# A change to a kernel

A Trainium2 kernel in raw Bass. Each change is traced through the code before it is run; then its result is given, and at the end why.

## The inputs

From the reference program:

~~~python
D_MODEL = 1024
BATCH = 1
SEQ = 256
DEPTH = 2
HEAD_DIM = 64
A_HEADS = 8
B_HEADS = 8
M_HEADS = 4
M_HEAD_DIM = 128
BRANCH_WIDTH = 512
N_BRANCH = 3
MOBA_BLOCK = 256
MOBA_TOPK = 3
IDX_HEADS = 8
IDX_DIM = 64
IDX_TOPK_MAX = 256
N_MEM = 256
ROPE_THETA = 500000.0
ROT_FRACTION = 4
Q_BLOCK = 128
RMS_EPS = 1e-6
IN_WIDTHS = (
    BRANCH_WIDTH, BRANCH_WIDTH, BRANCH_WIDTH, BRANCH_WIDTH,
    BRANCH_WIDTH, BRANCH_WIDTH, BRANCH_WIDTH, BRANCH_WIDTH,
    IDX_HEADS * IDX_DIM, IDX_DIM, IDX_HEADS,
    BRANCH_WIDTH, BRANCH_WIDTH,
    N_BRANCH * D_MODEL,
)
IN_COLS = sum(IN_WIDTHS)
GLA_HEADS = 4
GLA_WIDTH = GLA_HEADS * HEAD_DIM
GLA_GATE_RANK = 16
GLA_TAU = 16.0
GLA_CHUNK = 64
RWKV_HEADS = 4
RWKV_WIDTH = RWKV_HEADS * HEAD_DIM
RWKV_DECAY_RANK = 64
RWKV_ICLR_RANK = 64
RWKV_VRES_RANK = 32
RWKV_GATE_RANK = 160
RWKV_GN_EPS = 64e-5
NSA_HEADS = 8
NSA_KV_HEADS = 2
NSA_WIDTH = NSA_HEADS * HEAD_DIM
NSA_KV_WIDTH = NSA_KV_HEADS * HEAD_DIM
NSA_CMP_BLOCK = 32
def setup_inputs(seed=0):
    out = dict(first_inputs(seed))
    for name, value in second_inputs(seed + 1).items():
        if name != "x":
            out[name + "_2"] = value
    return out
def setup_inputs(seed=0):
    import zlib
    import numpy as np
    out = dict(_drawn_inputs(seed))
    spreads = {}
    factors = {'norm_g': 3.803,
     'mem_norm_g': 8.0,
     'final_g': 2.699,
     'gla_w_a2_2': 3.524,
     'gla_b_a_2': 8.0,
     'gla_ln_w_2': 7.358,
     'gla_ln_b_2': 8.0,
     'rwkv_mu_vres_2': 3.957,
     'rwkv_w2_2': 8.0,
     'rwkv_a0_2': 8.0,
     'rwkv_v0_2': 8.0,
     'rwkv_k_k_2': 40.163,
     'rwkv_k_a_2': 6.683,
     'rwkv_ln_w_2': 8.0,
     'rwkv_ln_b_2': 33.752,
     'nsa_pos_k_2': 64.0,
     'nsa_pos_v_2': 47.053}
    for name, (base, spread) in spreads.items():
        noise = np.random.default_rng([zlib.crc32(name.encode()), seed]).standard_normal(out[name].shape)
        drawn = base * np.exp(spread * noise) if base else spread * noise
        out[name] = jnp.asarray(drawn.astype(out[name].dtype))
    for name, factor in factors.items():
        out[name] = (out[name] * factor).astype(out[name].dtype)
    return out
~~~

## The kernel

This version passes the check below. Parts that the changes do not touch are left out, as marked.

~~~python
from contextlib import ExitStack
import numpy as np
import concourse.bass as bass
from concourse import mybir
P = 128
F32 = mybir.dt.float32
F32R = mybir.dt.float32r
ALU = mybir.AluOpType
ACT = mybir.ActivationFunctionType
AX_X = mybir.AxisListType.X
D = 1024
S = 256
NT = S // P
KC = D // P
DEPTH = 2
HALF = 512
BR = 512
HD = 64
# ... lines 19 to 22 left out
AQ, AK, AV, AG, BQ, BK, BV, BG, IQ = [BR * i for i in range(9)]
IK = IQ + 512
IW = IK + 64
MQ = IW + 8
# ... lines 27 to 30 left out
RAW = 3
SPLIT = 4
class Count:
    def __init__(self, ctx, nc, name):
        self.sem = ctx.enter_context(nc.semaphore(name))
        ctx.counts.append(self)
        self.n = 0
        self.base = 0
    def at(self, k):
        return self.sem, self.base + k
    def up(self):
        self.n += 1
        return self.sem, 1
# ... lines 44 to 55 left out
    def done(self, ins, signal=None):
        c = signal or self.chain
        ins.then_inc(c.sem, 1)
        c.n += 1
        self.open[c] = c.n
    def settle(self):
        for c, n in self.open.items():
            self.eng.wait_ge(c.sem, n)
        self.open = {}
class Weights:
    def __init__(self, ctx, nc, chip):
        self.nc, self.chip = nc, chip
        self.items, self.first, self.last = [], {}, {}
# ... lines 69 to 74 left out
    def add(self, layer, steps, sums, plain=()):
# ... lines 76 to 89 left out
    def begin(self, s):
        return self.first[self.layer, s]
# ... lines 92 to 106 left out
    def load(self, sp, stop):
        for i in range(self.loaded, stop):
            src, nk, w, _ = self.items[i]
            if i >= RAW:
                j = i - RAW
                if j in self.kth:
                    sp.wait_ge(self.lo_ready.sem, self.kth[j] + 1)
                else:
                    self.wait_used(sp, j)
            sp.dma_start(self.raw(i)[:, 0:nk, 0:w], src()).then_inc(self.landed[i % RAW].sem, 16)
        self.loaded = max(self.loaded, stop)
    def high(self, act, upto):
        while self.to_split < len(self.items) and self.to_split <= upto:
            i = self.to_split
            self.to_split += 1
            if i not in self.kth:
                continue
            k, (_, nk, w, _) = self.kth[i], self.items[i]
            if k >= SPLIT:
                self.wait_used(act, self.split_items[k - SPLIT])
            self.wait_landed(act, i)
            self.nc.scalar.copy(self.part(i, 0)[:, 0:nk, 0:w], self.raw(i)[:, 0:nk, 0:w]).then_inc(self.hi_ready.sem, 1)
# ... lines 129 to 164 left out
class Banks:
    def __init__(self, ctx, nc, name, aps):
        self.aps = aps
        self.index, self.layer = {}, 0
# ... lines 169 to 174 left out
    def at(self, use, layer=None):
        return self.index[self.layer if layer is None else layer, use]
# ... lines 177 to 191 left out
    def wait_filled(self, eng, use, layer=None):
        eng.wait_ge(self.filled.sem, self.at(use, layer) + 1)
    def read(self, eng, use, layer=None):
        self.wait_filled(eng, use, layer)
        return self.aps[self.at(use, layer) % len(self.aps)]
    def taken(self, eng, use):
        i, n = self.at(use), len(self.aps)
        eng.wait_ge(self.emptied[i % n].sem, i // n + 1)
    def drained(self, eng, use, layer=None):
        i, n = self.at(use, layer), len(self.aps)
        for k in range(max(0, i - n + 1), i + 1):
            eng.wait_ge(self.emptied[k % n].sem, k // n + 1)
    def empty(self, lane, ins, use, layer=None):
        i, n = self.at(use, layer), len(self.aps)
        c = self.emptied[i % n]
        c.n = i // n
        lane.done(ins, c)
# ... lines 209 to 221 left out
class Places:
    def __init__(self, ctx, nc):
        self.ctx, self.nc, self.offset = ctx, nc, {}
    def __call__(self, name, shape):
        self.offset[name] = -(-self.nc.sbuf_base // 32) * 32
        return self.ctx.enter_context(self.nc.sbuf_tensor(name, shape, F32))
    def over(self, name, place, shape, skip=0):
        return self.nc.alloc_sbuf_tensor_at(name, shape, F32R, offset=self.offset[place] + 4 * skip)
class Chip:
    def __init__(self, ctx, nc):
        def sb(name, shape, dtype=F32):
            return ctx.enter_context(nc.sbuf_tensor(name, shape, dtype))
        self.x = sb("x", [P, NT, D])
        self.xT = sb("xT", [P, KC, S], F32R)
        self.raw = sb("raw", [P, RAW, 2, HALF])
# ... lines 237 to 242 stand in the diff
IDX = [("i", t, g) for t in range(NT) for g in range(2)]
ATT = ([("a", t, g) for t in range(NT) for g in range(2)] + [("m", t, 0) for t in range(NT)]
# ... lines 245 to 249 left out
EARLY = [8, 9, 10, 11, 4, 5, 6, 0, 1, 2]
# ... lines 251 to 254 left out
STEPS1 = ([("mem", 0), ("mem", 1)] + [("in", j) for j in EARLY + LATE]
          + [("up", h, n) for h in range(2) for n in range(3)] + [("out", 0), ("out", 1)])
# ... lines 257 to 269 stand in the diff
    parts = []
    for s in STEPS1:
        w = HALF
        if s[0] == "in":
            c0, w = COLS1[s[1]]
            name = "w_in"
        elif s[0] == "up":
            name, c0 = "w_branch", s[1] * HALF
# ... lines 278 to 285 left out
def first_layers(ctx, nc, chip, A, W, PJ, TP, layers=DEPTH):
    with ExitStack() as place:
        sb = Places(place, nc)
        H = sb("H", [P, NT, IN1])
        H_lo = sb.over("H_low", "H", [P, NT, IN1])
        M = sb("M", [P, NT, D])
        M_lo = sb.over("M_low", "M", [P, NT, D])
        QKT = sb("QKT", [P, 5, 4, S])
        ysT = sb.over("ysT", "QKT", [P, 12, S])
        ikT = sb("ikT", [P, S])
        mqT = sb("mqT", [P, 4, S])
        kmT = sb("kmT", [P, 4, S])
        KV = sb("KV", [P, NT, D])
        gv = sb("gv", [P, DEPTH, 2 * KC])
        sm = sb("sm", [P, 2, 4, S])
        PT = sb("PT", [P, 2, NT, 4, P])
        mem_raw = M
        mn_hi = sb.over("mn_high", "sm", [P, KC, S])
        mn_lo = sb.over("mn_low", "PT", [P, KC, S])
# ... lines 305 to 307 left out
        ikd = sb("ikd", [P, NT, P])
        wi = sb("wi", [P, NT, 8])
        m8 = sb("m8", [P, 8])
        st = sb("st", [P, 3, NT])
        mst = sb("mst", [P, 3, NT])
# ... lines 313 to 319 stand in the diff
        n_mixed = COLS1[TAIL_STEPS[0][1]][0] - MIX
        assert len(LATE_PARTS) - TAIL >= 5
        fg = KV[:, 0, :]
        junk = QKT[:, 4, :, :].rearrange("p a s -> p (a s)")
        xg = QKT[:, 0:2, :, :].rearrange("p t a s -> p t (a s)")
# ... lines 325 to 333 stand in the diff
        sc_full, sc_read = Count(ctx, nc, "scores_full"), Count(ctx, nc, "scores_read")
        relu_ok, relu_used = Count(ctx, nc, "relu_ready"), Count(ctx, nc, "relu_used")
# ... lines 336 to 338 left out
        m_ok = Count(ctx, nc, "m_ready")
# ... lines 340 to 347 left out
        def turned(b, n=2):
            return b[:, 0:n * S].rearrange("p (c t) -> p c t", c=n)
        for l in range(layers):
# ... lines 351 to 354 left out
            if True:
                block = Engines(nc)
                @block.sync
                def _(sp):
                    if l == 0:
                        sp.dma_start(chip.ident[:], A["ident"]).then_inc(m_in[0].sem, 16)
                        mem = A["mem"].rearrange("b (t p) d -> p (b t) d", p=P)
                        for i in range(4):
                            d = slice(i * S, (i + 1) * S)
                            sp.dma_start(mem_raw[:, :, d], mem[:, :, d]).then_inc(m_in[i].sem, 16)
                            if i == 0:
# ... lines 366 to 378 stand in the diff
                def _(pe):
                    def turn(use, srcs):
                        b = TP.fill(pe, use)
                        for k, src in enumerate(srcs):
                            ins = pe.transpose(b[:, k * P:(k + 1) * P], src, chip.ident[:])
                        TP.full(ins)
                    def hi_of(T):
                        return lambda k, t: T[:, k, t * P:(t + 1) * P]
                    def step_part(s, n, parts_in=None, tiles=range(NT)):
                        hi, lo = hi_of(hT), lambda k, t: M_lo[:, t, k * P:(k + 1) * P]
                        if s[0] == "mem":
                            if s[1] == 0:
                                pe.wait_ge(mn_ok.sem, 4 * l + n + 1)
                            hi, lo = hi_of(mn_hi), hi_of(mn_lo)
                        elif s[0] == "up":
                            c0 = (AQ, BQ, MQ)[s[2]]
                            hi, lo = hi_of(ysT[:, 4 * s[2]:4 * s[2] + 4, :]), lambda k, t: H_lo[:, t, c0 + k * P:c0 + (k + 1) * P]
                        W.multiply(pe, s, n, hi, lo, tiles, parts_in=parts_in)
                    def step(s):
                        for n in range(W.end(s) - W.begin(s) + 1):
                            step_part(s, n)
                    def scores(n):
# ... lines 401 to 412 left out
                        ins.then_inc(*sc_full.up())
                    def turn_p(a):
# ... lines 415 to 422 left out
                        ins.then_inc(*pt_full.up())
# ... lines 424 to 438 left out
                    if l == 0:
                        for i in range(4):
                            pe.wait_ge(m_in[i].sem, 16 if i else 32)
                            turn(("mem", i), [mem_raw[:, t, (2 * i + c) * P:(2 * i + c + 1) * P] for c in range(2) for t in range(NT)])
                    step(("mem", 0))
                    if l == 0:
# ... lines 445 to 468 stand in the diff
                            for i in range(6):
                                c0 = [AQ, BQ, MQ][i // 2] + (i % 2) * 256
# ... lines 471 to 478 stand in the diff
                        if 0 <= a - 1 < len(ATT):
                            turn_p(a - 1)
                        if 0 <= a - 2 < len(ATT):
                            values(a - 2)
                    TP.drained(pe, ("y", 5))
                    def turn_m(h):
                        pe.wait_ge(*m_ok.at(NT * (h + 1)))
                        for i in (2 * h, 2 * h + 1):
                            turn(("m", i), [M[:, t, (2 * i + c) * P:(2 * i + c + 1) * P] for c in range(2) for t in range(NT)])
                    def m_parts(i):
                        return lambda: pe.wait_ge(*m_hi.at(i + 1)), lambda: TP.taken(pe, ("m", i))
# ... lines 490 to 504 left out
                def _(act):
                    lane = act_lane
# ... lines 507 to 530 stand in the diff
                        if s[0] == "in":
                            c0, w = COLS1[s[1]]
                            act.wait_ge(*h_rs.at(1))
                            PJ.empty(lane, nc.scalar.activation(H[:, t, c0:c0 + w], b[:, 0:w],
                                                                ACT.Sigmoid if s in TAIL_STEPS else ACT.Copy,
                                                                scale=st[:, 0, t:t + 1]), (s, t))
                        else:
                            act.wait_ge(mem_rs.sem, 1)
                            PJ.empty(lane, nc.scalar.activation(KV[:, t, s[1] * HALF:(s[1] + 1) * HALF], b[:, 0:HALF], ACT.Copy,
                                                                scale=mst[:, 0, t:t + 1]), (s, t))
                    def pace(s, n):
                        W.high(act, W.begin(s) + n + SPLIT - 1)
                        if W.begin(s) + n == W.end(s) and s[0] in ("in", "mem"):
                            for t in range(NT):
# ... lines 545 to 550 stand in the diff
                    for k in range(max(len(LATE_PARTS), len(GROUPS1) + 2)):
# ... lines 552 to 600 left out
                        pace(("out", 0), n)
# ... lines 602 to 607 stand in the diff
                    v = nc.vector
                    def by_tile(u):
# ... lines 610 to 628 stand in the diff
                        dve.wait_ge(*rt.at(1))
# ... lines 630 to 636 stand in the diff
                        b = TP.read(dve, ("h", i))
                        lane.done(v.tensor_tensor(hT[:, 2 * i:2 * i + 2, :], turned(b),
# ... lines 639 to 645 left out
                    def rope(c0, nh):
                        X = H[:, :, c0:c0 + nh * HD].rearrange("p t (h d) -> p t h d", d=HD)
                        n = NT * nh * 16
                        a_ = ra[:, 0:n].rearrange("p (t h d) -> p t h d", t=NT, d=16)
                        b_ = rb[:, 0:n].rearrange("p (t h d) -> p t h d", t=NT, d=16)
                        C = chip.rope1[:, :, 0, :]
                        Sn = chip.rope1[:, :, 1, :]
                        lane.done(v.tensor_tensor(a_, X[:, :, :, 0:16], C.unsqueeze(2).to_broadcast([P, NT, nh, 16]), ALU.mult))
                        lane.done(v.tensor_tensor(b_[:, :, :, 0:8], X[:, :, :, 8:16],
                                                  Sn[:, :, 0:8].unsqueeze(2).to_broadcast([P, NT, nh, 8]), ALU.mult))
                        lane.done(v.tensor_tensor(b_[:, :, :, 8:16], X[:, :, :, 0:8],
                                                  Sn[:, :, 8:16].unsqueeze(2).to_broadcast([P, NT, nh, 8]), ALU.mult))
# ... lines 658 to 682 stand in the diff
                        for _ in range(TOPK // 8):
                            lane.done(v.max(m8[:, :], a_))
# ... lines 685 to 691 left out
                    def output(a):
# ... lines 693 to 698 left out
                        c0 = {"a": AQ, "b": BQ, "m": MQ}[kind] + g * 4 * dv
                        TP.empty(lane, v.tensor_tensor(H[:, t, c0:c0 + 4 * dv].rearrange("p (a b d) -> p b a d", a=2, b=2),
                                                       b[:, 0:4 * dv].rearrange("p (b a d) -> p b a d", a=2, b=2),
                                                       rden[:, a, :].rearrange("p (b a) -> p b a", a=2).unsqueeze(3)
# ... lines 703 to 708 stand in the diff
                            for j in range(4):
# ... lines 710 to 752 left out
                    PJ.drained(dve, (("in", LATE[-1]), 1))
# ... lines 754 to 762 left out
                    for s in STEPS1:
                        if s[0] != "up":
                            continue
                        _, h, n = s
# ... lines 767 to 786 stand in the diff
                        for t in range(NT):
                            b = PJ.read(dve, (("out", h), t))
                            xs = x[:, t, half]
                            PJ.empty(lane, v.tensor_tensor(xs, b[:, :], xs, ALU.add), (("out", h), t))
# ... lines 791 to 796 stand in the diff
NQ = VRES + 32
# ... lines 798 to 805 left out
NV2 = 33
# ... lines 807 to 811 left out
NC = 15
# ... lines 813 to 815 left out
FCOLS = [(j * HALF, min(HALF, FFN - j * HALF)) for j in range(6)]
# ... lines 817 to 845 left out
    tp = [("x", t, i) for t in range(NT) for i in range(2)]
# ... lines 847 to 860 left out
def second_layers(ctx, nc, chip, A, out, W, PJ, TP, UB, LB, OB, layers=DEPTH):
    with ExitStack() as place:
        sb = Places(place, nc)
        x, xT, masks = chip.x, chip.xT, chip.masks
# ... lines 865 to 874 stand in the diff
        IC = sb("IC", [P, 2, S])
# ... lines 876 to 891 left out
        NS = H[:, :, RR:RR + HALF]
# ... lines 893 to 898 left out
        gate = sb("gate", [P, NT, 24])
# ... lines 900 to 916 stand in the diff
            o = top_of.get(part, 0)
# ... lines 918 to 922 left out
        KT = carve("nsa", [8, S])
        sm = carve("nsa", [2, 4, S])
        PT = carve("nsa", [2, NT, 4 * P])
        DD = PT.rearrange("p a k n -> p (a k n)").rearrange("p (t s a d) -> p t s a d", t=NT, s=8, a=2)
        BLK = carve("nsa", [2, 16, 2 * NC])
        AB, AK, RB, RK, SC = (carve("rec", [8, P]) for _ in range(5))
# ... lines 929 to 938 left out
        ev, before = {}, {}
        def E(name):
            if name not in ev:
                ev[name] = Count(ctx, nc, "e_" + name)
            return ev[name]
# ... lines 944 to 946 left out
        def turned(b, n=2):
            return b[:, 0:n * S].rearrange("p (c t) -> p c t", c=n)
# ... lines 949 to 952 left out
        for l in range(layers):
# ... lines 954 to 957 left out
          if True:
            block = Engines(nc)
            @block.sync
            def _(sp):
                def small(m):
                    for dst, src in ((vec[:], A["vec2"][m]), (sw[:], A["smallw"][m]), (posT[:], A["pos"][m]),
                                     (w2k[:, :, 0:HD], A["nsa_wk2_2"][m].rearrange("(c p) d -> p c d", p=P)),
                                     (w2k[:, :, HD:P], A["nsa_wk2_2"][m].rearrange("(c p) d -> p c d", p=P)),
# ... lines 966 to 975 stand in the diff
                    sp.wait_ge(*E("x1").at(NT))
                    small(l + 1)
                W.load(sp, W.end(("dn", 1)) + 1)
                if l == layers - 1:
                    rows = out.rearrange("(t p) d -> p t d", p=P)
                    for t in range(NT):
                        sp.wait_ge(E("x2").sem, NT * l + t + 1)
                        sp.dma_start(rows[:, t, :], x[:, t, :]).then_inc(E("out_written").sem, 16)
                    sp.wait_ge(E("out_written").sem, 16 * NT)
            @block.tensor
            def _(pe):
                def turn(use, srcs):
                    b = TP.fill(pe, use)
                    for k, src in enumerate(srcs):
                        ins = pe.transpose(b[:, k * P:(k + 1) * P], src, chip.ident[:])
                    TP.full(ins)
# ... lines 992 to 1000 left out
                def turn_x(t, i):
                    if l == 0:
                        pe.wait_ge(chip.xg_ok.sem, NT * i + t + 1)
# ... lines 1004 to 1008 left out
                def first_product(n, t):
                    W.multiply(pe, ("in", 0), n, by_feature(xT), by_feature(x_lo), [t], parts_in=(
                        lambda: pe.wait_ge(*E("x_high").at(2 * t + n // 2 + 1)), lambda: TP.taken(pe, ("x", t, n // 2))))
# ... lines 1012 to 1022 left out
                PJ.drained(pe, (("in", MIXED - 1), 1))
# ... lines 1024 to 1027 left out
                def small(use, w, rhs, start=True, stop=True):
                    b = TP.aps[TP.at(use) % 2]
                    for c in range(2):
                        ins = pe.matmul(b[:, c * S:(c + 1) * S], sw[:, w, c * P:(c + 1) * P], rhs, start=start, stop=stop)
# ... lines 1032 to 1038 stand in the diff
                pe.wait_ge(*E("ranks").at(1))
                TP.full(small(("mw",), 2, TM[:, 0, :]))
# ... lines 1041 to 1053 left out
                pe.wait_ge(*E("roped").at(1))
# ... lines 1055 to 1272 left out
                for t in range(NT):
# ... lines 1274 to 1276 left out
                    for n in range(KC // 2):
                        W.multiply(pe, ("gt", 0), n, by_feature(xT), by_feature(x1_lo), [t], parts_in=(
                            lambda: pe.wait_ge(*E("x1_high").at(2 * t + n // 2 + 1)), lambda: TP.taken(pe, ("x1", t, n // 2))))
                def turn_acts(j):
                    c0, w = FCOLS[j]
                    PJ.drained(pe, (("up", j), 1))
# ... lines 1283 to 1292 left out
                for j in range(2):
                    product(("dn", j), by_feature(aT), lambda k, t: H_lo[:, t, k * P:(k + 1) * P], apart=3 * j,
                            parts_in=lambda n: None if j or n < turned_before else (
                                lambda: pe.wait_ge(*E("a_high").at(n + 1)), lambda: TP.taken(pe, ("a", n))))
            @block.scalar
            def _(act):
# ... lines 1299 to 1304 left out
                i0 = W.begin(("in", 0))
                for n in range(1, 2 if l == 0 else 4):
# ... lines 1307 to 1313 stand in the diff
                W.high(act, i0 + 3)
                if l == 0:
                    PJ.drained(act, (("out", 1), NT - 1), L - 1)
# ... lines 1317 to 1449 left out
                for k in range(2):
# ... lines 1451 to 1469 left out
                    if k == 0:
# ... lines 1471 to 1476 left out
                        def sigmoids(j, tiles=range(NT)):
                            for t in tiles:
                                b = PJ.read(act, (("gt", j), t))
                                if j >= 1:
                                    PJ.drained(act, (("up", j - 1), t))
# ... lines 1482 to 1494 left out
            def _(dve):
# ... lines 1496 to 1524 left out
                if l == 0:
                    lane.done(v.memset(chip.vfirst[:, :, :], 0.0))
                    dve.wait_ge(*E("fin_sq").at(NT))
# ... lines 1528 to 1534 stand in the diff
                    def bc(w):
                        for _ in shape[1:-1] if len(shape) == 4 else shape[1:-1]:
                            w = w.unsqueeze(len(w.shape) - 1)
                        return w
                    n = len(shape)
                    lo, hi = (slice(None),) * (n - 1) + (slice(0, 32),), (slice(None),) * (n - 1) + (slice(32, 64),)
                    c_, s_ = C, Sn
                    while len(c_.shape) < n:
                        c_, s_ = c_.unsqueeze(len(c_.shape) - 1), s_.unsqueeze(len(s_.shape) - 1)
                    half = shape[:-1] + [32]
                    tt(a_, X, c_.to_broadcast(shape), ALU.mult)
                    tt(b_[lo], X[hi], s_[(slice(None),) * (n - 1) + (slice(0, 32),)].to_broadcast(half), ALU.mult, settle=False)
                    tt(b_[hi], X[lo], s_[(slice(None),) * (n - 1) + (slice(32, 64),)].to_broadcast(half), ALU.mult, settle=False)
                    tt(X, a_, b_, ALU.add, e)
                R10 = FT[:, F_R:F_R + 10, :]
                TP.drained(dve, ("f", 8))
# ... lines 1551 to 1558 left out
                PJ.drained(dve, (("in", MIXED), 1))
# ... lines 1560 to 1565 left out
                TP.drained(dve, ("mv",))
# ... lines 1567 to 1576 left out
                for t in range(NT):
                    PJ.drained(dve, (("in", len(COLS2) - 1), t))
# ... lines 1579 to 1896 left out
    def rope(theta, half):
        inv = np.float32(theta) ** (-np.arange(half, dtype=np.float32) / np.float32(half))
        ang = tok[:, :, None].astype(np.float32) * inv[None, None, :]
        c, s = np.cos(ang), np.sin(ang)
        return np.stack([np.concatenate([c, c], -1), np.concatenate([-s, s], -1)], axis=2).astype(np.float32)
    a["rope1"] = rope(500000.0, 8)
    a["rope2"] = rope(10000.0, 32)
    def at(v, size, off):
        out = np.zeros((DEPTH, size), np.float32)
        out[:, off:off + v.shape[1]] = v
        return out
# ... lines 1908 to 1944 left out
def build(nc, A, out, first=DEPTH, second=DEPTH):
    with Scope() as ctx:
        chip = Chip(ctx, nc)
        W = Weights(ctx, nc, chip)
        PJ = Banks(ctx, nc, "pj", [chip.bank(0), chip.bank(1)])
        TP = Banks(ctx, nc, "tp", [chip.bank(2), chip.bank(3)])
# ... lines 1951 to 1954 left out
        for l in range(first):
            first_plan(A, W, PJ, TP, l)
# ... lines 1957 to 1975 stand in the diff
    from concourse.bass_utils import run_bass_kernel_spmd as _run
    nc = _bacc.Bacc("TRN2", target_bir_lowering=False, num_devices=1)
    arrays = layout({n: np.asarray(v) for n, v in inputs.items()})
    A = {n: nc.dram_tensor("in_" + n, a.shape, F32, kind="ExternalInput").ap() for n, a in arrays.items()}
# ... lines 1980 to 1983 left out
~~~

## The check

Each version is built for the chip and then run in the instruction-level simulator with its race detector on. The run must end, and the outputs must be finite and agree with the reference within bounds. A version can fail by a data race, a semaphore race, a deadlock, NaN or inf, wrong values, a read of memory that it has not written, or a refusal by the build. The simulator fills memory that was never written with NaN and refuses most reads of bytes that still belong to an earlier tile.

## Change 1, to the kernel above

~~~diff
--- before.py
+++ after.py
@@ -237,6 +237,7 @@
         self.parts = sb("parts", [P, SPLIT, 2, 2, HALF], F32R)
         self.ident = sb("ident", [P, P])
         self.cbias = sb("cbias", [P, NT, S])
+        self.const = {}
         self.ps = ctx.enter_context(nc.psum_tensor("ps", [P, 8, HALF], F32))
     def bank(self, i):
         return self.ps[:, i, :]
@@ -257,13 +258,16 @@
 TAIL = len(GROUPS1) + 2
 LATE_PARTS = [(("in", j), n) for j in LATE for n in range(KC // 2)]
 TAIL_STEPS = [s for s, n in LATE_PARTS[TAIL:] if n == KC // 2 - 1]
+TURNS = {(4, 0): ("km", 0), (4, 1): ("km", 1), (4, 2): ("q", 4, 0), (4, 3): ("q", 4, 1),
+         (5, 0): ("ik",), (5, 1): ("mq", 0), (5, 2): ("mq", 1),
+         (0, 0): ("q", 2, 0), (0, 1): ("q", 2, 1), (0, 2): ("q", 3, 0), (0, 3): ("q", 3, 1)}
 def chunks(ap, k0, nk, c0, w):
     return ap[k0 * P:(k0 + nk) * P, c0:c0 + w].rearrange("(c p) n -> p c n", p=P)
 def first_plan(A, W, PJ, TP, l):
     PJ.add(l, [(s, t) for s in STEPS1 for t in range(NT)])
     tp = [("mem", i) for i in range(KC // 2)] if l == 0 else []
-    tp += [("h", i) for i in range(4)] + [("q", w, i) for w in (4, 0, 1, 2, 3) for i in range(2)] \
-        + [("ik",), ("mq", 0), ("mq", 1), ("km", 0), ("km", 1)]
+    tp += [("h", i) for i in range(4)] + [TURNS[k] for k in sorted(TURNS, key=lambda k: (EARLY.index(k[0]), k[1]))]
+    tp += [("q", w, i) for w in range(2) for i in range(2)]
     tp += [("o", i) for i in range(len(ATT))]
     tp += [("y", i) for i in range(6)] + [("m", i) for i in range(4)]
     TP.add(l, tp)
@@ -313,7 +317,7 @@
         nmx = sb("nmx", [P, len(ATT), 4])
         den = sb("den", [P, len(ATT), 4])
         rden = sb("rden", [P, len(ATT), 4])
-        up = sm[:, 0, 0:2, :].rearrange("p a s -> p (a s)")
+        up = sm[:, 0, :, :].rearrange("p (t a) s -> p t (a s)", t=NT)
         hT = chip.xT
         x = chip.x
         pairs = ((AQ, AG, AK), (BQ, BG, BK), (MQ, MG, IQ))
@@ -325,9 +329,9 @@
         chip.xg = xg
         g_in, x_in, c_in, fg_in = (Count(ctx, nc, n) for n in ("gains_in", "x_in", "consts_in", "final_gain_in"))
         m_in = [Count(ctx, nc, f"memory_in{i}") for i in range(4)]
-        mem_sq, mem_rt, mem_sc, mem_rs = (Count(ctx, nc, n) for n in ("mem_squares", "mem_root", "mem_scaled", "mem_rescaled"))
+        mem_sq, mem_rt, mem_sc, mem_rs, mem_cp = (Count(ctx, nc, n) for n in ("mem_squares", "mem_root", "mem_scaled", "mem_rescaled", "mem_copied"))
         h_sq, h_rt, h_sc, h_rs = (Count(ctx, nc, n) for n in ("h_squares", "h_root", "h_scaled", "h_rescaled"))
-        xg_ok = Count(ctx, nc, "xg_ready")
+        xg_ok, mn_hi_ok = Count(ctx, nc, "xg_ready"), Count(ctx, nc, "mn_high_ready")
         chip.xg_ok = xg_ok
         mn_ok = Count(ctx, nc, "mn_ready")
         roped = Count(ctx, nc, "roped")
@@ -366,13 +370,15 @@
                                 W.load(sp, 1)
                                 sp.dma_start(gv[:, 0, :], A["vec1"][0]).then_inc(g_in.sem, 16)
                                 sp.dma_start(gv[:, 1, :], A["vec1"][1]).then_inc(g_in.sem, 16)
-                        W.load(sp, RAW)
+                        W.load(sp, RAW + 2)
                         sp.dma_start(x[:], A["x"].rearrange("b (t p) d -> p (b t) d", p=P)).then_inc(x_in.sem, 16)
+                        W.load(sp, W.begin(("in", EARLY[1])))
                         sp.dma_start(chip.cbias[:], A["cbias"]).then_inc(c_in.sem, 16)
                         sp.dma_start(chip.rope1[:], A["rope1"]).then_inc(c_in.sem, 16)
                     W.load(sp, W.begin(("up", 0, 0)))
                     if last_layer:
                         sp.wait_ge(*y_gated.at(6))
+                        chip.load_consts(sp)
                         sp.dma_start(fg, A["final_g"].partition_broadcast(P)).then_inc(fg_in.sem, 16)
                     W.load(sp, W.end(("out", 1)) + 1)
                 @block.tensor
@@ -445,24 +451,31 @@
                         pe.wait_ge(x_in.sem, 16)
                     else:
                         PJ.drained(pe, (("out", 1), NT - 1), l - 1)
-                    for i in range(4):
-                        turn(("h", i), [x[:, t, (2 * i + c) * P:(2 * i + c + 1) * P] for c in range(2) for t in range(NT)])
-                    step(("mem", 1))
+                    for n in range(4):
+                        turn(("h", n), [x[:, t, (2 * n + c) * P:(2 * n + c + 1) * P] for c in range(2) for t in range(NT)])
+                        step_part(("mem", 1), n)
                     TP.drained(pe, ("h", 3))
+                    def turn_q(w, i):
+                        c0 = (AQ, AK, BQ, BK, IQ)[w]
+                        pe.wait_ge(*roped.at((4, 4, 3, 3, 1)[w]))
+                        turn(("q", w, i), [H[:, t, c0 + (2 * i + c) * P:c0 + (2 * i + c + 1) * P] for c in range(2) for t in range(NT)])
+                    def turn_in(use):
+                        if use[0] == "q":
+                            turn_q(use[1], use[2])
+                        elif use[0] == "ik":
+                            pe.wait_ge(*roped.at(2))
+                            turn(use, [ikd[:, t, :] for t in range(NT)])
+                        elif use[0] == "mq":
+                            PJ.drained(pe, (("in", 11), 1))
+                            turn(use, [H[:, t, MQ + (2 * use[1] + c) * P:MQ + (2 * use[1] + c + 1) * P] for c in range(2) for t in range(NT)])
+                        else:
+                            PJ.drained(pe, (("mem", 1), 1))
+                            turn(use, [KV[:, t, (2 * use[1] + c) * P:(2 * use[1] + c + 1) * P] for c in range(2) for t in range(NT)])
                     for j in EARLY:
-                        step(("in", j))
-                    for w, c0 in ((4, IQ), (0, AQ), (1, AK), (2, BQ), (3, BK)):
-                        pe.wait_ge(*roped.at({4: 1, 0: 2, 1: 2, 2: 3, 3: 3}[w]))
-                        for i in range(2):
-                            turn(("q", w, i), [H[:, t, c0 + (2 * i + c) * P:c0 + (2 * i + c + 1) * P]
-                                               for c in range(2) for t in range(NT)])
-                    pe.wait_ge(*roped.at(4))
-                    turn(("ik",), [ikd[:, t, :] for t in range(NT)])
-                    for i in range(2):
-                        turn(("mq", i), [H[:, t, MQ + (2 * i + c) * P:MQ + (2 * i + c + 1) * P] for c in range(2) for t in range(NT)])
-                    PJ.drained(pe, (("mem", 1), 1))
-                    for i in range(2):
-                        turn(("km", i), [KV[:, t, (2 * i + c) * P:(2 * i + c + 1) * P] for c in range(2) for t in range(NT)])
+                        for n in range(KC // 2):
+                            step_part(("in", j), n)
+                            if (j, n) in TURNS:
+                                turn_in(TURNS[j, n])
                     for k in range(max(len(LATE_PARTS), len(GROUPS1) + 2)):
                         if k == len(LATE_PARTS) - 1:
                             pe.wait_ge(*y_gated.at(6))
@@ -471,8 +484,13 @@
                                 turn(("y", i), [H[:, t, c0 + c * P:c0 + (c + 1) * P] for c in range(2) for t in range(NT)])
                         if k < len(LATE_PARTS):
                             step_part(*LATE_PARTS[k])
+                        if k < 4:
+                            turn_q(k // 2, k % 2)
                         if k == 0:
-                            TP.drained(pe, ("km", 1))
+                            TP.taken(pe, ("q", 4, 1))
+                            TP.taken(pe, ("ik",))
+                        if k == len(IDX):
+                            TP.drained(pe, ("q", 1, 1))
                         if k < len(GROUPS1):
                             scores(k)
                         a = k - len(IDX)
@@ -507,24 +525,29 @@
                     if l == 0:
                         for i in range(4):
                             b = TP.read(act, ("mem", i))
-                            TP.empty(lane, nc.scalar.copy(chip.memT[:, 2 * i:2 * i + 2, :], turned(b)), ("mem", i))
+                            lane.done(nc.scalar.copy(chip.memT[:, 2 * i:2 * i + 2, :], turned(b)), mem_cp)
                             W.high(act, min(i, 2))
-                        for i in range(4):
-                            act.wait_ge(m_in[i].sem, 16 if i else 32)
+                    else:
+                        for n in range(1, 4):
+                            W.high(act, W.begin(("mem", 0)) + n)
+                    def rescales():
+                        if l == 0:
+                            for i in range(4):
+                                act.wait_ge(m_in[i].sem, 16 if i else 32)
+                            for t in range(NT):
+                                lane.done(nc.scalar.activation(junk, mem_raw[:, t, :], ACT.Square, accum_out=mst[:, 0, t:t + 1]), mem_sq)
+                                lane.settle()
+                            act.wait_ge(x_in.sem, 16)
+                        else:
+                            PJ.drained(act, (("out", 1), NT - 1), l - 1)
                         for t in range(NT):
-                            lane.done(nc.scalar.activation(junk, mem_raw[:, t, :], ACT.Square, accum_out=mst[:, 0, t:t + 1]), mem_sq)
+                            lane.done(nc.scalar.activation(junk, x[:, t, :], ACT.Square, accum_out=st[:, 0, t:t + 1]), h_sq)
                             lane.settle()
-                        act.wait_ge(x_in.sem, 16)
-                    else:
-                        PJ.drained(act, (("out", 1), NT - 1), l - 1)
-                    for t in range(NT):
-                        lane.done(nc.scalar.activation(junk, x[:, t, :], ACT.Square, accum_out=st[:, 0, t:t + 1]), h_sq)
-                        lane.settle()
-                    if l == 0:
-                        act.wait_ge(*mem_sc.at(1))
-                        lane.done(nc.scalar.activation(mst[:, 2, :], mst[:, 1, :], ACT.Sqrt), mem_rt)
-                    act.wait_ge(*h_sc.at(1))
-                    lane.done(nc.scalar.activation(st[:, 2, :], st[:, 1, :], ACT.Sqrt), h_rt)
+                        if l == 0:
+                            act.wait_ge(*mem_sc.at(1))
+                            lane.done(nc.scalar.activation(mst[:, 2, :], mst[:, 1, :], ACT.Sqrt), mem_rt)
+                        act.wait_ge(*h_sc.at(1))
+                        lane.done(nc.scalar.activation(st[:, 2, :], st[:, 1, :], ACT.Sqrt), h_rt)
                     lane.settle()
                     def take(s, t):
                         b = PJ.read(act, (s, t))
@@ -545,6 +568,8 @@
                                 take(s, t)
                     for s in [("mem", 0), ("mem", 1)] + [("in", j) for j in EARLY]:
                         for n in range(KC // 2):
+                            if s == ("mem", 0) and n == KC // 2 - 1:
+                                rescales()
                             if s == ("in", EARLY[0]) and n == KC // 2 - 1:
                                 TP.drained(act, ("h", 3))
                             pace(s, n)
@@ -602,6 +627,11 @@
                     m_high(1)
                     for j, n in ((0, 2), (0, 3), (1, 0), (1, 1)):
                         pace(("out", j), n)
+                        if (j, n) == (0, 2) and not last_layer:
+                            act.wait_ge(*m_ok.at(2 * NT))
+                            for k in range(KC):
+                                lane.done(nc.scalar.activation(mn_hi[:, k, :], chip.memT[:, k, :], ACT.Copy,
+                                                               scale=gv[:, l + 1, KC + k:KC + k + 1]), mn_hi_ok)
                 @block.vector
                 def _(dve):
                     lane = dve_lane
@@ -610,19 +640,26 @@
                         return u.rearrange("p (t n) -> p t n", t=NT)
                     def low_of(k):
                         return M_lo[:, :, k * P:(k + 1) * P]
-                    def memory(m):
+                    def memory_first():
                         for i in range(4):
+                            b = TP.read(dve, ("mem", i))
                             two = slice(2 * i, 2 * i + 2)
-                            if m == 0:
-                                TP.taken(dve, ("mem", i))
+                            lane.done(v.tensor_tensor(mn_hi[:, two, :], turned(b),
+                                                      gv[:, 0, KC + 2 * i:KC + 2 * i + 2].unsqueeze(2).to_broadcast([P, 2, S]), ALU.mult))
                             lane.settle()
-                            lane.done(v.tensor_tensor(mn_hi[:, two, :], chip.memT[:, two, :],
-                                                      gv[:, m, KC + 2 * i:KC + 2 * i + 2].unsqueeze(2).to_broadcast([P, 2, S]), ALU.mult))
+                            dve.wait_ge(*mem_cp.at(i + 1))
+                            for c in range(2):
+                                k = 2 * i + c
+                                lane.done(v.scalar_tensor_tensor(out=mn_lo[:, k, :], in0=b[:, c * S:(c + 1) * S], scalar=gv[:, 0, KC + k:KC + k + 1],
+                                                                 in1=mn_hi[:, k, :], op0=ALU.mult, op1=ALU.subtract), mn_ok if c else None)
                             lane.settle()
-                            for k in (2 * i, 2 * i + 1):
-                                lane.done(v.scalar_tensor_tensor(out=mn_lo[:, k, :], in0=chip.memT[:, k, :], scalar=gv[:, m, KC + k:KC + k + 1],
-                                                                 in1=mn_hi[:, k, :], op0=ALU.mult, op1=ALU.subtract),
-                                          mn_ok if k % 2 else None)
+                            TP.empty(lane, v.memset(m8[:, 0:1], 0.0), ("mem", i))
+                    def memory(i):
+                        for k in (2 * i, 2 * i + 1):
+                            dve.wait_ge(mn_hi_ok.sem, k + 1)
+                            lane.done(v.scalar_tensor_tensor(out=mn_lo[:, k, :], in0=chip.memT[:, k, :], scalar=gv[:, l + 1, KC + k:KC + k + 1],
+                                                             in1=mn_hi[:, k, :], op0=ALU.mult, op1=ALU.subtract),
+                                      mn_ok if k % 2 else None)
                     def rescale(w, sq, sc, rt, rs):
                         dve.wait_ge(*sq.at(NT))
                         lane.done(v.tensor_scalar(w[:, 1, :], w[:, 0, :], 1.0 / D, RMS_EPS, ALU.mult, ALU.add), sc)
@@ -630,7 +667,7 @@
                         lane.done(v.reciprocal(w[:, 0, :], w[:, 2, :]), rs)
                     if l == 0:
                         dve.wait_ge(g_in.sem, 32)
-                        memory(0)
+                        memory_first()
                         rescale(mst, mem_sq, mem_sc, mem_rt, mem_rs)
                     rescale(st, h_sq, h_sc, h_rt, h_rs)
                     for i in range(4):
@@ -658,25 +695,33 @@
                         lane.settle()
                         lane.done(v.tensor_tensor(X[:, :, :, 0:16], a_, b_, ALU.add), roped)
                         lane.settle()
+                    if l == 0:
+                        dve.wait_ge(c_in.sem, 32)
+                    def take_turned(use):
+                        b = TP.read(dve, use)
+                        if use[0] == "q":
+                            ins = v.tensor_copy(QKT[:, use[1], 2 * use[2]:2 * use[2] + 2, :], turned(b))
+                        elif use[0] == "ik":
+                            ins = v.tensor_copy(ikT[:, :], b[:, 0:S])
+                        else:
+                            ins = v.tensor_copy({"mq": mqT, "km": kmT}[use[0]][:, 2 * use[1]:2 * use[1] + 2, :], turned(b))
+                        TP.empty(lane, ins, use)
                     PJ.drained(dve, (("in", 9), 1))
                     rope(IQ, 9)
                     lane.done(v.tensor_scalar(wi[:, :, :], H[:, :, IW:IW + 8], 8.0 ** -0.5, None, ALU.mult))
-                    PJ.drained(dve, (("in", 1), 1))
-                    rope(AQ, 16)
-                    rope(BQ, 16)
                     lane.done(v.tensor_copy(ikd[:, :, 0:HD], H[:, :, IK:IK + HD]))
                     lane.settle()
                     lane.done(v.tensor_copy(ikd[:, :, HD:P], H[:, :, IK:IK + HD]), roped)
-                    for w in (4, 0, 1, 2, 3):
-                        for i in range(2):
-                            b = TP.read(dve, ("q", w, i))
-                            TP.empty(lane, v.tensor_copy(QKT[:, w, 2 * i:2 * i + 2, :], turned(b)), ("q", w, i))
-                    b = TP.read(dve, ("ik",))
-                    TP.empty(lane, v.tensor_copy(ikT[:, :], b[:, 0:S]), ("ik",))
-                    for nm, dst in (("mq", mqT), ("km", kmT)):
-                        for i in range(2):
-                            b = TP.read(dve, (nm, i))
-                            TP.empty(lane, v.tensor_copy(dst[:, 2 * i:2 * i + 2, :], turned(b)), (nm, i))
+                    for j, c0 in ((4, None), (5, BQ), (0, None), (1, AQ)):
+                        if c0 is not None:
+                            PJ.drained(dve, (("in", j), 1))
+                        if c0 == AQ:
+                            rope(c0, 16)
+                        for n in range(KC // 2):
+                            if (j, n) in TURNS:
+                                take_turned(TURNS[j, n])
+                        if c0 == BQ:
+                            rope(c0, 16)
                     def top(t):
                         nk = P * (t + 1)
                         a_ = acc[:, t, 0:nk]
@@ -703,6 +748,8 @@
                                                        .to_broadcast([P, 2, 2, dv]), ALU.mult), ("o", a))
                     for k in range(len(GROUPS1) + 2):
                         a = k - len(IDX)
+                        if k < 4:
+                            take_turned(("q", k // 2, k % 2))
                         if k < len(IDX):
                             _, t, g = IDX[k]
                             dve.wait_ge(*sc_read.at(k + 1))
@@ -767,20 +814,17 @@
                         for t in range(NT):
                             b = PJ.read(dve, (s, t))
                             gate = H[:, t, MIX + n * D + h * HALF:MIX + n * D + (h + 1) * HALF]
+                            if n:
+                                lane.settle()
+                            PJ.empty(lane, v.tensor_tensor(up[:, t, :] if n else M[:, t, h * HALF:(h + 1) * HALF], b[:, :], gate, ALU.mult), (s, t))
+                        for t in range(NT if n else 0):
                             dst = M[:, t, h * HALF:(h + 1) * HALF]
-                            if n == 0:
-                                PJ.empty(lane, v.tensor_tensor(dst, b[:, :], gate, ALU.mult), (s, t))
-                            else:
-                                lane.settle()
-                                PJ.empty(lane, v.tensor_tensor(up, b[:, :], gate, ALU.mult), (s, t))
-                                lane.settle()
-                                lane.done(v.tensor_tensor(dst, dst, up, ALU.add), m_ok if n == 2 else None)
+                            lane.settle()
+                            lane.done(v.tensor_tensor(dst, dst, up[:, t, :], ALU.add), m_ok if n == 2 else None)
                         if (h, n) == (1, 0):
                             m_low(0)
                     m_low(1)
-                    if not last_layer:
-                        memory(l + 1)
-                    else:
+                    if last_layer:
                         dve.wait_ge(fg_in.sem, 16)
                     for h in range(2):
                         half = slice(h * HALF, (h + 1) * HALF)
@@ -791,6 +835,9 @@
                             if last_layer:
                                 lane.settle()
                                 lane.done(v.tensor_tensor(xg[:, t, half], xs, fg[:, half], ALU.mult), xg_ok)
+                            elif t == NT - 1:
+                                memory(2 * h)
+                                memory(2 * h + 1)
 GQ, GK, GV, GG, GLR = 0, 256, 512, 768, 1024
 RR, RK_, RV, RWA, RG = 1040, 1296, 1552, 1808, 1936
 VRES = 2096
@@ -865,10 +912,16 @@
         H = sb("H2", [P, NT, IN2])
         H_lo = sb.over("H2_low", "H2", [P, NT, IN2])
         OT = xT
+        arena = sb("arena", [P, 10240])
         FT = sb("FT", [P, len(WIN), S])
         LD = sb("LD", [P, 4, S])
         CUM = sb("CUM", [P, 4, S])
         EP = sb("EP", [P, 4, S])
+        vec = sb("vec2s", [P, NV2])
+        posT = sb("posT", [P, 2, 16])
+        sw = sb("smallw", [P, 6, S])
+        w2k = sb("w2k", [P, 2, P])
+        w2v = sb("w2v", [P, 2, HD])
         EE = sb("EE", [P, 4, S])
         EN = sb("EN", [P, 2, S])
         EM = LD[:, 2:4, :]
@@ -900,17 +953,11 @@
         fst = sb("fst", [P, 3, NT])
         junk = EP.rearrange("p a s -> p (a s)")
         st = sb("st2", [P, 4, 16])
-        vec = sb("vec2s", [P, NV2])
-        posT = sb("posT", [P, 2, 16])
-        sw = sb("smallw", [P, 6, S])
-        w2k = sb("w2k", [P, 2, P])
-        w2v = sb("w2v", [P, 2, HD])
         nmx = sb("nmx2", [P, len(GROUPS2), 4])
         den = sb("den2", [P, len(GROUPS2), 4])
         fac = sb("fac2", [P, len(GROUPS2), 4])
         bn = sb("bn", [P, NT, 2, 6])
         mv = sb("mv", [P, NT, 2])
-        arena = sb("arena", [P, 10240])
         top_of = {}
         def carve(part, shape):
             n = int(np.prod(shape))
@@ -966,10 +1013,7 @@
                                      (w2v[:], A["nsa_wv2_2"][m].rearrange("(c p) d -> p c d", p=P))):
                         sp.dma_start(dst, src).then_inc(E("small_in").sem, 16)
                 if l == 0:
-                    PJ.drained(sp, (("out", 0), NT - 1), L - 1)
-                    for dst, src in ((chip.rope2, A["rope2"]), (chip.cmpb, A["cmpb"]),
-                                     (chip.rowv, A["rowv"]), (chip.ones, A["ones"]), (chip.masks, A["masks"]), (chip.reset, A["reset"])):
-                        sp.dma_start(dst[:], src).then_inc(E("consts_in").sem, 16)
+                    W.load(sp, W.begin(("in", 1)))
                     small(0)
                 W.load(sp, W.begin(("gt", 3)))
                 if l < layers - 1:
@@ -1032,7 +1076,7 @@
                     return ins
                 TP.fill(pe, ("mv",))
                 pe.wait_ge(E("small_in").sem, 96 * (l + 1))
-                pe.wait_ge(E("consts_in").sem, 96)
+                pe.wait_ge(chip.consts_in.sem, 96)
                 pe.wait_ge(*E("shifted").at(1))
                 TP.full(small(("mv",), 1, FT[:, F_VR, :]))
                 TP.fill(pe, ("mw",))
@@ -1307,7 +1351,7 @@
                     W.high(act, i0 + n)
                 x_high(0)
                 if l == 0:
-                    W.high(act, i0 + 2)
+                    W.high(act, i0 + 3)
                 else:
                     before["root"]()
                 x_high(1)
@@ -1528,7 +1572,7 @@
                     lane.done(v.tensor_scalar(fst[:, 1, :], fst[:, 0, :], 1.0 / D, RMS_EPS, ALU.mult, ALU.add), E("fin_sc"))
                     dve.wait_ge(*E("fin_rt").at(1))
                     lane.done(v.reciprocal(fst[:, 0, :], fst[:, 2, :]), E("fin_rs"))
-                    dve.wait_ge(E("consts_in").sem, 96)
+                    dve.wait_ge(chip.consts_in.sem, 96)
                 dve.wait_ge(E("small_in").sem, 96 * (l + 1))
                 ra, rb = (u.rearrange("p a s -> p (a s)").rearrange("p (t h d) -> p t h d", t=NT, d=HD) for u in (EP, EE))
                 def rope(X, a_, b_, C, Sn, shape, e=None):
@@ -1957,19 +2001,24 @@
         for l in range(second):
             second_plan(A, W, PJ, TP, UB, LB, OB, first + l, l)
         W.low(nc.gpsimd)
+        chip.consts_in = Count(ctx, nc, "consts2_in")
         with ExitStack() as c1:
+            c0 = -(-nc.sbuf_base // 32) * 32
+            for n, shape in (("rope2", [P, NT, 2, HD]), ("cmpb", [P, NT, P]), ("ones", [P, P]), ("masks", [P, 9, P]),
+                             ("reset", [P, S]), ("rowv", [P, NT])):
+                chip.const[n] = nc.alloc_sbuf_tensor_at("at_" + n, shape, F32, offset=c0)
+                c0 += 4 * int(np.prod(shape[1:]))
             chip.memT = c1.enter_context(nc.sbuf_tensor("memT", [P, KC, S], F32))
             chip.rope1 = c1.enter_context(nc.sbuf_tensor("rope1s", [P, NT, 2, 16], F32))
+            def load_consts(sp):
+                for n, t in chip.const.items():
+                    sp.dma_start(t[:], A[n]).then_inc(chip.consts_in.sem, 16)
+            chip.load_consts = load_consts
             first_layers(ctx, nc, chip, A, W, PJ, TP, first)
-        def sb(name, shape):
-            return ctx.enter_context(nc.sbuf_tensor(name, shape, F32))
-        chip.vfirst = sb("vfirst", [P, 2, S])
-        chip.rope2 = sb("rope2s", [P, NT, 2, HD])
-        chip.cmpb = sb("cmpb", [P, NT, P])
-        chip.rowv = sb("rowv", [P, NT])
-        chip.ones = sb("ones", [P, P])
-        chip.masks = sb("masks", [P, 9, P])
-        chip.reset = sb("reset", [P, S])
+        ctx.enter_context(nc.sbuf_tensor("consts", [P, KC * S + NT * 2 * 16], F32))
+        chip.vfirst = ctx.enter_context(nc.sbuf_tensor("vfirst", [P, 2, S], F32))
+        chip.rope2, chip.cmpb, chip.ones, chip.masks, chip.reset, chip.rowv = (
+            chip.const[n] for n in ("rope2", "cmpb", "ones", "masks", "reset", "rowv"))
         second_layers(ctx, nc, chip, A, out, W, PJ, TP, UB, LB, OB, second)
 def kernel(**inputs):
     import concourse.bacc as _bacc
~~~

### Trace

1. Hunks in order.
- Chip: adds the `const` dict.
- `TURNS` and `first_plan`: a new order of TP uses (PSUM banks 2 and 3).
- `up` becomes `sm[:, 0]` split by tile, 512 columns each.
- New counts `mem_cp` and `mn_hi_ok`.
- SP: loads to `RAW + 2`, then x, then more weights, then `cbias` and `rope1`; `load_consts` is called after `y_gated` 6.
- PE: `h` turns interleave with mem 1; the q/ik/mq/km turns interleave with EARLY products; q0 and q1 turns move into the late loop.
- ACT: `rescales()` moves into mem 0, n=3; `mn_hi` for the next layer is made on ACT.
- DVE: `memory_first`, `memory(i)`, `take_turned` and a new rope order; the gated sums use the two-tile `up`.
- Second layers: `arena`, `vec`, `posT`, `sw`, `w2k`, `w2v` change places; `consts_in` moves to chip; SP's `PJ.drained` before `small(0)` goes.
- `build`: constants are placed over `memT` and `rope1`, later covered by `consts`.

2. TP order against PE order. Sorted by EARLY = [8,9,10,11,4,5,6,0,1,2], TURNS gives km0, km1, q4.0, q4.1, ik, mq0, mq1, q2.0, q2.1, q3.0, q3.1, followed by q0.0, q0.1, q1.0, q1.1. PE issues (4,0)..(4,3), (5,0)..(5,2), (0,0)..(0,3), then `turn_q(k // 2, k % 2)` for k=0..3. The first `o` use needs a=k-4 with `values(a - 2)`, so k≥6. Plan and fills agree. In layer 0, mem holds 0-3, h 4-7, km0 8, km1 9, q4.0 10, q4.1 11, ik 12, mq0 13, mq1 14.

3. Rope counts. DVE raises `roped` for IQ (1), `ikd` (2), BQ (3), AQ (4). PE waits `(4, 4, 3, 3, 1)[w]` for q and 2 for ik. The thresholds match the new order.

4. Start of layer 0. Can `rescales()` hang ACT? Before it ACT has run pace at n=0,1,2, so highs reach item 5. Item 4 needs item 0's use by PE, which needs `mn_ok` 1. `memory_first` reads TP mem 0, needs `mem_cp` 1, and ACT raises that in its first loop. Item 5 lies beyond `W.load(sp, RAW + 2)`, but the x load between has no wait and the next load call covers it. `mem_sc` comes from DVE after `memory_first`, and each mem bank is emptied by the memset after `lane.settle()`. `mem_cp.at(i+1)` also puts ACT's read before that release. This part proceeds.

5. mem 1 and `h`. PE turns h0, h1 and wants h0 emptied for h2. DVE reads h after `rescale(st, ...)`, which needs only ACT's square and root, both inside `rescales()`. x has landed without depending on them. PE's mem 0, n=3 part needs item 3's split, made by pace n=0. PE can get on to h, and DVE then drains it.

6. EARLY, j=8..11, then j=4. DVE passes `PJ.drained(dve, (("in", 9), 1))` and ropes IQ; its `c_in` wait of 32 is met by two DMAs. At (4,0) PE waits mem 1 drained and fills use 8; at (4,1) it fills 9; at (4,2) use 10 needs 8 emptied. DVE's first loop trip, `(4, None)`, has no PJ wait and takes km0, km1, q4.0, q4.1. That trip runs through.

7. Trip j=5, first on DVE:
`if c0 is not None: PJ.drained(dve, (("in", j), 1))`
With c0=BQ this precedes `take_turned(TURNS[j, n])`. `drained` waits `emptied` for both PJ banks through index (in 5, t=1). Those increments come from ACT's `take`, which `pace` reaches only when `W.begin(s) + n == W.end(s)`, and `PJ.read` needs the bank marked full, so PE must have finished part (in 5, n=3).

8. The same trip on PE: part (5,0), fill ik (use 12, bank 2, after q4.0 was emptied); part (5,1), fill mq0 (use 13, bank 3, after q4.1); part (5,2), then `turn(("mq", 1), ...)` calls `TP.fill` for use 14, which is bank 2 again, still holding ik. Who empties ik? Only DVE's `take_turned(("ik",))`, through `TP.empty`. DVE has not reached it: it stands in `PJ.drained` for (in 5, 1). Part (5,3) follows mq1 in PE's program.

9. Does anything break the cycle? `Banks.fill` is in left-out lines; its body is not seen. TP has exactly `[chip.bank(2), chip.bank(3)]`, and `emptied` is kept per bank with value `i // n + 1`, which is what a refill must await. A fill without that wait would overwrite ik unread, and the passing code reused two banks over dozens of turns with only these releases. ACT cannot help, since its `take` for in 5 needs PE's last part. The wait on PE blocks its later matmuls, as its instruction stream runs in order. So PE waits ik emptied, DVE waits in 5 drained, and in 5 waits PE: a closed ring on every schedule.

10. Would j=0 and j=1 show the same? `(0, None)` takes q2 and q3 with no PJ wait, and j=1 has no TURNS entry. Only j=5 has both a drain and three turns, one more than the two banks hold.

11. Later places, briefly. Constants: 256+256+128+1152+256+2 = 2050 floats, under 2048+64 = 2112 in `memT` plus `rope1`; placement fits, and `load_consts` runs only in the last layer after `y_gated` 6, when `memT` has no readers left. ACT's `mn_hi` write over `sm` waits `m_ok` 2*NT=4, raised by the last reads of `up`. DVE's `memory(i)` waits `mn_hi_ok.sem` at k+1, up to 8. With DEPTH=2 that count is used in layer 0 only, so no layer offset is missing.

12. `small(0)` now follows `W.load(sp, W.begin(("in", 1)))` instead of a PJ drain. Its target addresses against first-layer tensors depend on sizes not all printed, so a race there stays open, but it is reached only after both first layers.

13. Weighing: the ring in steps 7 to 9 is met in layer 0, before any late part, and does not depend on timing. An unseen piece is `fill`'s wait, strongly implied by the per-bank counts. The forecast is that PE stops at the second mq turn and the run never ends.

Verdict before the run: it deadlocks (chance of passing: 4 in 100).

### Result

The version failed with a data race.

~~~text
PsumBankConflict: PSUM bank conflict (core 0): DVE READ(ps) and the earlier Activation READ(ps) both use PSUM bank 2, partitions 0-31, and nothing orders them: the earlier instruction is Activation instruction #1 and engine DVE is only synchronized with Activation instructions through #0.
Prior Instruction I-2921 : ACT TensorCopy wait:S[tp_filled]>=1 out=[dt.float32@memT_set:[[2048, 128], [1, 512]]] in=[dt.float32@ps_set+1024:[[4096, 128], [1, 512]]]  update:S[mem_copied]++1
Current Instruction I-3504 : DVE TensorTensor wait:S[tp_filled]>=1 out=[dt.float32r@mn_high_882_set:[[2048, 128], [1, 512]]] in=[dt.float32@ps_set+1024:[[4096, 128], [1, 512]], dt.float32@gv_set+8:[[32, 128], [1, 2], [0, 256]]] op=AluOpType.mult  update:S[dve1]++1
~~~

## Trying a fix

The message names two readers of PSUM bank 2: ACT's copy of turned memory into `memT`, instruction #1, and DVE's multiply into `mn_high`. Both wait only for `tp_filled` 1. DVE has no wait that covers ACT's #1, so the two may read one bank and partitions together, which is a conflict even between reads. The change set it off: `memory_first` multiplies from `turned(b)` at once, and `dve.wait_ge(*mem_cp.at(i + 1))` stands after that first read. The old code waited with `TP.taken` and read `memT`. DVE has to wait for ACT's copy before its first read of the bank; ACT's copy of a turn never waits for DVE's read of that turn, so that direction closes no ring. The ring of trace steps 7 to 9 is a second fault: `PJ.drained` for in 5 precedes the take of ik, which PE needs before part (5,3). The patch puts the takes of ik, mq0 and mq1 before that wait.

~~~diff
--- before.py
+++ after.py
@@ -644,9 +644,9 @@
                         for i in range(4):
                             b = TP.read(dve, ("mem", i))
+                            dve.wait_ge(*mem_cp.at(i + 1))
                             two = slice(2 * i, 2 * i + 2)
                             lane.done(v.tensor_tensor(mn_hi[:, two, :], turned(b),
                                                       gv[:, 0, KC + 2 * i:KC + 2 * i + 2].unsqueeze(2).to_broadcast([P, 2, S]), ALU.mult))
                             lane.settle()
-                            dve.wait_ge(*mem_cp.at(i + 1))
                             for c in range(2):
                                 k = 2 * i + c
@@ -714,12 +714,9 @@
                     lane.done(v.tensor_copy(ikd[:, :, HD:P], H[:, :, IK:IK + HD]), roped)
                     for j, c0 in ((4, None), (5, BQ), (0, None), (1, AQ)):
-                        if c0 is not None:
-                            PJ.drained(dve, (("in", j), 1))
-                        if c0 == AQ:
-                            rope(c0, 16)
                         for n in range(KC // 2):
                             if (j, n) in TURNS:
                                 take_turned(TURNS[j, n])
-                        if c0 == BQ:
+                        if c0 is not None:
+                            PJ.drained(dve, (("in", j), 1))
                             rope(c0, 16)
                     def top(t):
~~~

ACT's copy now ends before either DVE read of each mem bank, and the memset still releases the bank after both. DVE takes ik, mq0 and mq1 before it waits for in 5, so PE can refill bank 2 and reach part (5,3). The BQ rope still precedes the q2 and q3 takes, and j=1 has no turn, so the `roped` thresholds stand. The main risk is a hidden race, above all `small(0)` over first-layer memory, whose addresses are not all printed. Chance of passing: 66 in 100.

The patched version failed with a data race.

~~~text
RaceCondition: Single-core race (core 0)
WRITE(w2v) without proper synchronization with prior op READ(KV) which is DVE instruction #384, but this WRITE is only synchronized with DVE instructions through #383. The current op is SDMA packets on HWDGE queue of SP (qSPDynamicHW) engines 0,1,2,3,4,5,6,7,8,9,10,11,12,13,14,15 (#226 on engine 0).
Prior Instruction I-7025 : DVE TensorTensor wait:S[pj_emptied1]>=55 out=[dt.float32@QKT_set+1024:[[5120, 128], [1, 512]]] in=[dt.float32@x_set+1024:[[2048, 128], [1, 512]], dt.float32@KV_set:[[2048, 128], [1, 512]]] op=AluOpType.mult  update:S[xg_ready]++1
Current Instruction I-7053 :  SP DMACopy out=[dt.float32@w2v_set:[[128, 128], [64, 2], [1, 64]]] in=[dt.float32@in_nsa_wv2_2_set:[[64, 128], [8192, 2], [1, 64]]] queue=qSPDynamicHW mode=Copy oob_is_err=True cce_op=AluOpType.bypass single_packet=False ant_dge_precooked=True  update:S[e_small_in]+=16
~~~

### A second try, on top of the first

The run got past the first PSUM race and the ring at in 5; both are gone, and a race that they hid now shows, the one trace step 12 left open. SP writes `w2v`, now placed over first-layer `KV`, which holds `fg`. DVE #384 is the product into `xg` for h=0, t=1: its `x_set+1024` is tile 1, first half. SP is ordered only through #383, likely the `PJ.empty` add just before. The change moved `w2v` with `vec`, `posT`, `sw` and `w2k`, and dropped the drain before `small(0)`. Restoring that drain would count only the add too, since `xg_ok` rises one instruction later. SP has to wait for the readers of `fg` themselves: two halves times NT tiles give `xg_ok` 4, which also covers the h=1 products and DVE's earlier work.

~~~diff
--- before.py
+++ after.py
@@ -1012,4 +1012,5 @@
                 if l == 0:
                     W.load(sp, W.begin(("in", 1)))
+                    sp.wait_ge(chip.xg_ok.sem, 2 * NT)
                     small(0)
                 W.load(sp, W.begin(("gt", 3)))
~~~

Every DVE read of `fg` raises `xg_ok`, and SP passes 4 only after all of them, so the five destinations of `small(0)` no longer meet first-layer readers on DVE. The wait closes no ring: those products need only weights that SP has loaded and `fg_in`, whose DMA was issued before. The weights for in 0 are queued before the wait too. What stays open is an overlap of the moved `arena`, `EP` or `FT` with a first-layer tensor, whose addresses rest on left-out sizes. Chance of passing: 80 in 100.

The patched version passed the check.

The pass confirms both orderings: ACT's copy before DVE's reads, and `small(0)` after four `xg_ok` rises. The patched version was not run on a chip. The patch cures both races. The failing read was the second rise, so the h=1 waits may exceed what `w2v` needs; the sizes that would settle this are left out. "Both are gone" claims too much of the ring: no run met it, and none tested the moved takes alone.

## Why change 1 failed

For the first race the deciding rule, given by the message and by the Trainium skill's page "PSUM — Partial Sum Buffer", is that two engines must be ordered on one bank and quadrant even when both only read. Before the change DVE waited `TP.taken(dve, ("mem", i))` and read `chip.memT`, so it did not touch the bank for that product.

A chip can be harmed. The page measured ScalarE reads against VectorE reads raising `PSUM_COLLISION`, mostly with wrong data, when they overlap. Both start from one signal, so overlap is possible; it was not run on a chip.

The second race has its own rule: a DMA that reuses the bytes of an earlier tensor must be ordered after the last reader of those bytes. A bank's release signals the add that empties the bank, and an increment does not vouch for a later instruction that reads something else.

The trace in hindsight. Step 4 went wrong. It quoted `mem_cp.at(i+1)` as putting ACT's read before the bank's release and closed there. That is true of the release, but it never asked where ACT's read stands relative to DVE's first read.

Step 13's forecast that the run stops at the second mq turn is therefore false as well: the conflict at ACT instruction #1 comes long before the mq turns.

The ring of steps 7 to 9 was not run. The printed order supports it: `PJ.drained` for in 5 stood before `take_turned`, with three turns on two banks. The patched version takes the turns first and passes, which fits the ring being real, though the body of `fill` is not shown.

Step 12 was right to leave a race open at `small(0)`, and the second run met it. Its remark that the point "is reached only after both first layers" is false: SP runs its own stream, and no wait held its copy behind DVE's last products of the first layers.

To carry over. When a change makes a second engine read a PSUM bank directly instead of an SBUF copy, check that a wait orders its first access against the other engine's read. A wait that protects only the bank's release is not enough. When it moves tensors over older ones, check that each new write is ordered after every earlier read and write of those bytes.
